# Transformer trunk: spatial gating, differential attention and two gated feed-forward layers

A Trainium2 kernel in Tile, and a series of changes to it. Each change is traced through the code, then its result is given.

The kernel keeps activations transposed in eight `xs` tiles of 128 by 1024 and splits fp32 operands into a high and a low F32R part, so that a product takes three matmuls into one PSUM bank. `ffn_up` forms 2 by 2 blocks of weights and activations and replaces eight block products by the seven products `B11`, `B21`, `T1`, `T2`, `T3`, `B22` and `T4`, with weights passing through `raw0`, `raw1` and `w1`. `Entry` adds each projection into `xt`, spills it to DRAM by DMA, squares it on the scalar engine, and makes a column sum and a broadcast `row` on the tensor engine. Data dependencies come from the accesses of each tile, and `T.order` adds `NoSync` edges that fix the order of issue along lists of noted instructions.

## The inputs

The reference program's inputs, by name, type and shape:

~~~text
x: float32 [1, 1024, 1024]
a_norm: float32 [1, 1024]
a_w_in: float32 [1, 1024, 2048]
a_v_norm: float32 [1, 1024]
a_w_sp: float32 [1, 8, 128, 128]
a_b_sp: float32 [1, 8, 128]
a_w_out: float32 [1, 1024, 1024]
ffn_norm: float32 [2, 1024]
ffn_w_gu: float32 [2, 1024, 5632]
ffn_w_down: float32 [2, 2816, 1024]
kv_norm: float32 [1024]
kv_w: float32 [1024, 2048]
b_norm: float32 [1, 1024]
b_w_q: float32 [1, 1024, 1024]
b_lambda: float32 [1, 4, 64]
b_subln: float32 [1, 128]
b_w_o: float32 [1, 1024, 1024]
final_norm: float32 [1024]
~~~

## The kernel

This version passes the check below. Parts that the changes do not touch are left out, as marked.

~~~python
import math
from contextlib import ExitStack, contextmanager
import concourse.bass as bass
import concourse.tile as tile
from concourse import mybir
from concourse.masks import make_identity
from concourse._compat import with_exitstack
F32 = mybir.dt.float32
F32R = mybir.dt.float32r
BF16 = mybir.dt.bfloat16
AF = mybir.ActivationFunctionType
ALU = mybir.AluOpType
PSUM = bass.MemoryType.PSUM
P = 128
D = 1024
S = 1024
KD = D // P
NT = S // P
FF = 2816
NF = FF // P
H = 8
EPS = 1e-6
BIG = 3.0e38
AHEAD = 700
MANUAL = {mybir.EngineType.PE}
LAM_INIT = 0.8 - 0.6 * math.exp(-0.3 * 1)
class Tensor:
    def __init__(self, tc, engine):
        self.tc, self.engine, self.kept = tc, engine, None
    def matmul(self, *args, **kw):
        return self._keep(self.engine.matmul(*args, **kw))
    def transpose(self, *args, **kw):
        return self._keep(self.engine.transpose(*args, **kw))
    def _keep(self, i):
        if self.kept is not None:
            self.kept.append(i.ins)
        return i
    @staticmethod
    def note(store, name, i):
        store.setdefault(name, []).append(i.ins)
    @contextmanager
    def keep(self, store, name):
        before = self.kept
        if name:
            self.kept = store.setdefault(name, [])
        yield
        self.kept = before
    def order(self, store, names):
        line = [i for n in names for i in store[n]]
        info = mybir.DependencyInfo(mybir.DependencyClass.NoSync, mybir.DependencyReason.DATA)
        for a, b in zip(line, line[1:]):
            self.tc.add_manual_dep(b, a.name, info, reason="order of issue")
@with_exitstack
def trunk(ctx, tc, out, x, a_norm, w_z, w_u, gv, w_spT, b_sp, w_out, ffn_norm, w_gu, w_down,
          kv_norm, w_k, w_v, b_norm, w_q, b_lambda, b_subln, w_o, final_norm):
    nc = tc.nc
    V, A, G = nc.vector, nc.scalar, nc.gpsimd
    T = Tensor(tc, nc.tensor)
    def pool(stack, name, bufs=1, **kw):
        return stack.enter_context(tc.tile_pool(name=name, bufs=bufs, reuse_waits="tile", **kw))
    def right(stack, name, bufs=1):
        return pool(stack, name, bufs, side="right")
    const = ctx.enter_context(tc.tile_pool(name="const", bufs=1))
    sm = pool(ctx, "small", 4)
    xs = pool(ctx, "xs", 8)
    ident = const.tile([P, P], F32, name="ident")
    make_identity(nc, ident)
    mhalf = const.tile([P, 1], F32, name="mhalf")
    V.memset(mhalf, -0.5)
    mean = const.tile([P, 1], F32, name="mean")
    V.memset(mean, 1.0 / D)
    junk = const.tile([P, P], BF16, name="junk")
    A.activation(junk[:, :1], mhalf, AF.Gelu_apprx_tanh)
    def col(ap, n, name):
        t = const.tile([P, n], F32, name=name)
        nc.sync.dma_start(out=t, in_=ap)
        return t
    def bcast(p, ap, name, n=D, **kw):
        t = p.tile([P, n], F32, name=name, **kw)
        nc.sync.dma_start(out=t, in_=ap.partition_broadcast(P))
        return t
    def new_x(src=None):
        ts = []
        for t in range(NT):
            ts.append(xs.tile([P, D], F32, name="x", tag="xs"))
            if src is not None:
                nc.sync.dma_start(out=ts[t], in_=src[t])
        return ts
    def rstd_of(ss, scale, name):
        m = sm.tile([P, 1], F32, name=name + "_m", tag="s_m")
        V.tensor_scalar(m, ss, scale, EPS, ALU.mult, ALU.add)
        r = sm.tile([P, 1], F32, name=name + "_r", tag="s_r")
        G.tensor_tensor(r, m, mhalf, op=ALU.pow)
        return r
    HALF = (slice(0, 512), slice(512, 1024))
    marks = {}
    class Norm:
        def __init__(self, c, acc, sq):
            self.c, self.n, self.acc, self.sq, self.parts = c, c.stop - c.start, acc, sq, []
        def add(self, x, last=False):
            part = self.acc if not self.parts else self.sq()
            A.activation(part, x[:, self.c], AF.Square)
            if not self.parts or last == "part":
                self.parts.append(part)
            else:
                return (V if last else G).tensor_tensor(self.acc, self.acc, part, op=ALU.add)
        def finish(self, col, row, name=None):
            nt = self.n // P
            with T.keep(line, name and name + ("col",)):
                for j in range(nt):
                    for i, p in enumerate(self.parts):
                        T.matmul(col[:, j:j + 1], p[:, j * P:j * P + P], mean, start=i == 0, stop=i == len(self.parts) - 1)
            m = sm.tile([P, 4], F32, name="nm4")
            i = V.tensor_scalar(m[:, :nt], col[:, :nt], EPS, None, ALU.add)
            if name:
                T.note(line, name + ("mean",), i)
            r = sm.tile([P, 4], F32, name="nr4")
            marks["pow"] = G.tensor_tensor(r[:, :nt], m[:, :nt], mhalf.broadcast_to([P, nt]), op=ALU.pow).ins
            with T.keep(line, name and name + ("row",)):
                for j in range(nt):
                    T.transpose(row[:, j * P:j * P + P], r[:, j:j + 1].broadcast_to([P, P]), ident)
            return r
    def scale(x, c, row, gain=None):
        n = c.stop - c.start
        if gain is None:
            return V.tensor_tensor(x[:, c], x[:, c], row[:, :n], op=ALU.mult)
        return V.scalar_tensor_tensor(x[:, c], x[:, c], gain, row[:, :n], ALU.mult, ALU.mult)
    def split(hi, lo, src):
        A.copy(hi, src)
        return V.tensor_tensor(lo, src, hi.bitcast(F32), op=ALU.subtract)
    def new_hT(*pools):
        hi, lo = [], []
        for h in range(2):
            hp = pools[h % len(pools)]
            hi.append(hp.tile([P, KD, 512], F32R, name="hT_hi", tag="hT"))
            lo.append(hp.tile([P, KD, 512], F32R, name="hT_lo", tag="hT"))
        return hi, lo
    class Pieces:
        def __init__(self, raw_pool, raw_tag, w_pools, pattern):
            self.raw, self.raw_tag, self.w, self.pattern, self.n = raw_pool, raw_tag, w_pools, pattern, 0
        def __call__(self, ap, gain=None, raw=None, parts=1):
            if raw is None:
                raw = self.raw.tile([P, 1024], F32, name="raw", tag=self.raw_tag)
# ... lines 144 to 147 left out
            hi = p.tile([P, 1024], F32R, name="w_hi")
            lo = p.tile([P, 1024], F32R, name="w_lo")
            if gain is None:
                for i in range(parts):
                    c = slice(i * 1024 // parts, (i + 1) * 1024 // parts)
                    split(hi[:, c], lo[:, c], raw[:, c])
            elif gain.shape[1] == 2:
                for k in range(2):
                    c = slice(k * 512, k * 512 + 512)
                    A.activation(hi[:, c], raw[:, c], AF.Copy, scale=gain[:, k:k + 1])
                    V.scalar_tensor_tensor(lo[:, c], raw[:, c], gain[:, k:k + 1], hi[:, c].bitcast(F32), ALU.mult, ALU.subtract)
            else:
                v = raw.rearrange("p (k c) -> p k c", c=P)
                G.tensor_tensor(v, v, gain.unsqueeze(2).broadcast_to([P, KD, P]), op=ALU.mult)
                split(hi, lo, raw)
            return hi, lo
    def mm3(ps, terms, name=None):
        n = len(terms)
        for i, ((ah, al), (bh, bl)) in enumerate(terms):
            with T.keep(line, name and name + (2 * i // n,)):
                T.matmul(ps, ah, bh, start=(i == 0), stop=False)
                T.matmul(ps, ah, bl, start=False, stop=False)
                T.matmul(ps, al, bh, start=False, stop=(i == n - 1))
    line = {}
    def proj_rows(mmp, hT, get_piece, ncb, post, name, skip=0):
        hi, lo = hT
        for cb in range(ncb):
            ws = [get_piece(cb, kp) for kp in range(4)]
            for t in range(0 if cb else skip, NT):
                h, c = t // 4, slice((t % 4) * P, (t % 4) * P + P)
                ps = mmp.tile([P, 512], F32, name="mm")
                terms = []
                for k in range(KD):
                    wh, wl = ws[k // 2]
                    cs = slice((k % 2) * 512, (k % 2) * 512 + 512)
                    terms.append(((hi[h][:, k, c], lo[h][:, k, c]), (wh[:, cs], wl[:, cs])))
                mm3(ps, terms, (name, cb, t))
                post(cb, t, ps)
# ... lines 186 to 192 left out
    def ffn_up(entry, layer, ascr):
        with ExitStack() as st:
            xt = entry.xt
            order = (("T1", "T2", "raw0", "raw1", "T4", "s", "w1", "S"), ("T3", "B22", "B21", "B11"))
            if layer:
                order = (("w1", "raw1", "raw0", "S", "B11", "T1", "T2", "B21"), ("T4", "s", "T3", "B22"))
            ps = {n: (pool, right)[side](st, f"g{n}{layer}", {"w1": 3, "s": 2}.get(n, 1)) for side in range(2) for n in order[side]}
            w1, op, sp, raw1, raw0 = (ps[n] for n in ("w1", "s", "S", "raw1", "raw0"))
            mmp = [pool(st, f"gmm{n}{layer}", 2, space=PSUM) for n in "ZYX"]
            hi, lo = {}, {}
            for n in ("B11", "B21", "T1", "T2", "B22", "T3", "T4"):
                p = ps[n]
                hi[n] = p.tile([P, 4, 512], F32R, name=n + "h")
                lo[n] = p.tile([P, 4, 512], F32R, name=n + "l")
            def put(n, k, src):
                T.note(line, ("lo", layer, n, k), split(hi[n][:, k], lo[n][:, k], src))
            h0, h1 = HALF
            def difference(name, to, a, b):
                T.note(line, ("d", layer) + name, (V if name == ("T2", 3) else G).tensor_tensor(to, a, b, op=ALU.subtract))
                return to
            sources = {
                "B11": lambda k: entry.scale(k, 0), "B21": lambda k: entry.scale(k + 4, 0), "B22": lambda k: xt[k + 4][:, h1],
                "T1": lambda k: difference(("T1", k), xt[k][:, h0], entry.scale(k, 1), xt[k][:, h0]),
                "T2": lambda k: difference(("T2", k), xt[k][:, h0], entry.scale(k + 4, 1), xt[k][:, h0]),
                "T3": lambda k: difference(("T3", k), xt[k][:, h1], xt[k + 4][:, h1], xt[k][:, h1]),
                "T4": lambda k: difference(("T4", k), xt[k + 4][:, h0], xt[k + 4][:, h0], xt[k][:, h0])}
            with tc.high_priority(offset=AHEAD):
                for n in ("B11", "B21", "T1", "T2"):
                    for k in range(4):
                        put(n, k, sources[n](k))
            if layer:
                names = [("scale", 1, 0, k) for k in range(KD)] + [("lo", 1, n, k) for n in ("B11", "B21") for k in range(4)]
                for i, m in zip((3, 7, 11, 14, 17), range(3, KD)):
                    names.insert(i, ("sum", 1, 1, m))
                T.order(line, names)
            n_w, n_raw = [0], [0]
            def weight(src, name):
                i = n_w[0]
                n_w[0] += 1
                if i < 12 or i % 7 < 2:
                    w = w1.tile([P, 2, 4, P], F32R, name="wg")
                else:
                    w = xs.tile([P, 2, 4, P], F32R, name="wg", tag="xs")
                T.note(line, name, split(w[:, 0], w[:, 1], src))
                return w
            def unit(j, gu, res):
                def product(ps, src, b, start):
                    w = weight(src, ("w", layer, j, gu, b))
                    for k in range(4):
                        with T.keep(line, (layer, j, gu, b, k)):
                            T.matmul(ps, w[:, 0, k], hi[b][:, k], start=start and k == 0, stop=False, skip_group_check=not start)
                            T.matmul(ps, w[:, 0, k], lo[b][:, k], start=False, stop=False, skip_group_check=not start)
                            T.matmul(ps, w[:, 1, k], hi[b][:, k], start=False, stop=k == 3, skip_group_check=not start)
                raw = (raw1 if n_raw[0] % 2 else raw0).tile([P, 2, 2, 4, P], F32, name="graw")
                n_raw[0] += 1
                nc.sync.dma_start(out=raw.rearrange("p a b k c -> p (a b k c)"), in_=w_gu[layer, j, gu])
                a11, a12, a21, a22 = raw[:, 0, 0], raw[:, 0, 1], raw[:, 1, 0], raw[:, 1, 1]
                s = {n: sp.tile([P, 4, P], F32, name=n) for n in ("S1", "S2", "S3", "S4")}
                T.note(line, ("S1", layer, j, gu), G.tensor_tensor(s["S1"], a21, a22, op=ALU.add))
                T.note(line, ("S2", layer, j, gu), G.tensor_tensor(s["S2"], s["S1"], a11, op=ALU.subtract))
                T.note(line, ("S4", layer, j, gu), G.tensor_tensor(s["S4"], a12, s["S2"], op=ALU.subtract))
                T.note(line, ("S3", layer, j, gu), G.tensor_tensor(s["S3"], a11, a21, op=ALU.subtract))
                Z, Y, X = (p.tile([P, 512], F32, name="mm") for p in mmp)
                def snap(name, src):
                    r = op.tile([P, 512], F32, name=f"{name}{gu}", bufs=2 - gu)
                    A.copy(r, src)
                    return r
                def second():
                    product(Y, a12, "B21", True)
                    T.note(line, ("c11", layer, j, gu), V.tensor_tensor(c11, c11, Y, op=ALU.add))
                product(X, a11, "B11", True)
                c11 = snap("c11", X)
                if j == 0:
                    yield
                    second()
                    yield
                product(Z, s["S1"], "T1", True)
                c22 = snap("c22", Z)
                if j == 0:
                    yield
                product(X, s["S2"], "T2", False)
                c12 = snap("c12", X)
                if j:
                    second()
                else:
                    yield
                product(X, s["S3"], "T3", False)
                V.tensor_tensor(c22, c22, X, op=ALU.add)
                if j == 0:
                    yield
                product(Z, s["S4"], "B22", False)
                V.tensor_tensor(c12, c12, Z, op=ALU.add)
                if j == 0:
                    yield
                product(X, a22, "T4", False)
                res += [c11, c12, X, c22]
            def gate(g):
                c11, c12, X, c22 = g
                c21 = op.tile([P, 512], F32, name="c210")
                for c in (c11, c22, c12):
                    A.activation(c, c, AF.Silu)
                A.activation(c21, X, AF.Silu)
                return c11, c12, c21, c22
            def finish(j, g, u):
                c11, c12, c21, c22 = g
                d11, d12, X, d22 = u
                for c, d, ch, h in ((c11, d11, j, 0), (c22, d22, j + NF // 2, 1), (c12, d12, j, 1), (c21, X, j + NF // 2, 0)):
                    V.tensor_tensor(c, c, d, op=ALU.mult)
                    nc.sync.dma_start(out=ascr[ch, :, h * 512:h * 512 + 512], in_=c)
            g, u = [], []
            first = [unit(0, 0, g), unit(0, 1, u)]
            names = entry.names
            for b in ("B11", "B21", "T1", "T2"):
                for gu in range(2):
                    with tc.high_priority(offset=2 * AHEAD):
                        next(first[gu])
                    names += [(layer, 0, gu, b, k) for k in range(4)]
            for gu, n in enumerate(("col", "row")):
                names.insert(names.index((layer, 0, layer or gu, "B11", 2 if gu else 3 - 3 * layer)) + 1, (f"x{layer}", 1, n))
            T.order(line, names)
            for n in ("T3", "B22", "T4"):
                for k in range(4):
                    put(n, k, sources[n](k))
                for gu in range(2):
                    next(first[gu], None)
            names = [("scale", layer, 1, k) for k in range(4)] + [("w", layer, 0, 0, "T1")]
            for k in range(4):
                names += [("lo", layer, "T1", k), ("scale", layer, 1, k + 4)]
            names.insert(-1, ("w", layer, 0, 1, "T1"))
            names += [("w", layer, 0, 0, "T2"), ("lo", layer, "T2", 0), ("d", layer, "T2", 3), ("lo", layer, "T2", 1)]
            names += [("c11", layer, 0, 0), ("lo", layer, "T2", 2), ("lo", layer, "T2", 3)]
            names += [("w", layer, 0, 1, "T2"), ("c11", layer, 0, 1)]
            for n in ("T3", "B22", "T4"):
                names += [("w", layer, 0, 0, n)] + [("lo", layer, n, k) for k in range(4)] + [("w", layer, 0, 1, n)]
            T.order(line, names)
            names = [("d", layer, "T1", k) for k in range(4)]
            names += [("S1", layer, 0, 1)]
            names += [("d", layer, "T2", k) for k in range(3)] + [("S2", layer, 0, 1)]
            names += [("d", layer, "T3", k) for k in range(4)] + [("S3", layer, 0, 1), ("S4", layer, 0, 1)]
            T.order(line, names + [("d", layer, "T4", k) for k in range(4)])
            gg = gate(g)
            finish(0, gg, u)
            for j in range(1, NF // 2):
# ... lines 336 to 341 left out
                finish(j, gg, u)
            T.order(line, [(layer, NF // 2 - 1, gu, b, half) for gu in range(2)
                           for b in ("B11", "T1", "T2", "B21", "T3", "B22", "T4") for half in range(4)])
    def ffn_down(layer, ascr, xscr, ending):
        half = NF // 2
        groups = ((0, 5), (5, 6))
        with ExitStack() as st:
            def padding(floats):
                pool(st, f"dpad{floats}{layer}").tile([P, floats], F32, name="pad")
# ... lines 351 to 367 left out
            def load(g, j0, n):
                ts = [p.tile([P, 6, k, 512], F32, name=f"t{i}") for i, (p, k) in enumerate(((t0_p, 2), (t1_p, 2), (t2_p, 2), (t3_p, 4)))]
                for q, part, h in ((0, 0, 0), (1, 0, 1), (3, 1, 1), (2, 1, 0)):
                    step = 3 if g or q else 1
                    for i in range(0, n, step):
                        e = min(i + step, n)
                        c = slice(part * half + j0 + i, part * half + j0 + e)
                        hs = slice(h * 512, h * 512 + 512)
                        for slot, src in enumerate((ascr[c], w_down[layer, c])):
                            last_load[0] = nc.sync.dma_start(out=ts[q][:, i:e, slot], in_=src[:, :, hs].rearrange("n p c -> p n c"))
                return ts
            def operands(pairs, name, keep=False):
                ops = []
                more = t1_p.tile([P, 3, 2, 2, 512], F32R, name="more", tag="t1") if keep else None
                for i, r in enumerate(pairs):
                    o = more[:, i] if keep and i < 3 else cp.tile([P, 2, 2, 512], F32R, name="comb")
                    A.copy(o[:, 0], r)
                    i = V.tensor_tensor(o[:, 1], r, o[:, 0].bitcast(F32), op=ALU.subtract)
                    T.note(line, name + ("lo",), i)
                    ops.append(o)
                return ops
            def multiply(ps, ops, a_first, start, c=slice(0, 512), whole=None, name=None):
                n = len(ops)
                whole = n if whole is None else whole
                a, b = (0, 1) if a_first else (1, 0)
                order = [(i, m) for i in range(whole) for m in range(4)] + [(i, m) for m in range(4) for i in range(whole, n)]
                for at, (i, m) in enumerate(order):
                    h, l = ops[i][:, 0], ops[i][:, 1]
# ... lines 396 to 400 left out
            def product(ps, pairs, a_first, start, name):
                name = ("product", layer, g, name)
                multiply(ps, operands(pairs, name), a_first, start, name=name)
            def after_lo(name, i, op):
                T.order({0: [line["product", layer, g, name, "lo"][i], op.ins]}, [0])
            def add(ps, half, cb, c=slice(0, 512), after=None, name=None):
                for m in range(4):
                    d = xt[cb * 4 + m][:, half * 512 + c.start:half * 512 + c.stop]
                    i = V.tensor_tensor(d, d, ps[m][:, c], op=ALU.add)
                    if name:
                        T.note(line, ("add", layer, g, name, m), i)
                    if after:
                        after(cb * 4 + m)
            four = lambda p: [p[m].tile([P, 512], F32, name="d") for m in range(4)]
            xt = None
            for g, (j0, n) in enumerate(groups):
# ... lines 417 to 422 left out
                X = four(px)
                product(X, [t0[:, i] for i in range(n)], True, True, 0)
                add(X, 0, 0)
                Z = four(pz)
# ... lines 427 to 447 left out
                if not last:
# ... lines 449 to 451 left out
                    Y = four(pz)
# ... lines 453 to 460 left out
                Y = four(pz)
# ... lines 462 to 474 left out
                for q, c in enumerate(end.cols):
                    multiply(X, ops, True, False, c, 0 if q else n - 3, ("down", layer, q))
                    add(X, 1, 0, c, note(1, q), ("last", q))
                    if q:
                        end.scale(q)
                    end.finish(1 + q)
                end.scale(len(end.cols))
                if layer:
                    def adds(q):
                        x, a = ([(n, m) for m in range(4)] for n in (("add", 1, g, ("last", q)), ("acc", 1, q)))
                        r = [x[0], x[1], a[0], x[2], a[1], x[3], a[2], a[3]]
                        return [n + (m,) for n, m in r if n + (m,) in line]
                    names = [("gscale", 1, 0, k) for k in range(NT)]
                    for k in range(5, NT):
                        at = names.index(("gscale", 1, 0, k - 2))
                        names[at:at] = [("acc", 1, q, k) for q in range(2)]
                    T.order(line, names)
                    T.order(line, [("operands", 1, "lo")] + adds(0) + adds(1))
                    first = line["dscale", 1]
                    T.order({0: line["acc", 1, 1, 2] + first[:2] + line["down", 1, 2, "mean"] + first[2:] + line["dscale", 2]}, [0])
            return xt
    class Ending:
        def __init__(self, xt, pool, psum, place, layer, cols, spill=None, gain=None):
            self.xt, self.psum, self.place, self.layer, self.cols, self.spill, self.gain = xt, psum, place, layer, cols, spill, gain
            self.pool = pool
            if len(cols) > 1:
                y = place.tile([P, len(cols), NT, 256], F32, name="y", tag="t2")
                self.y = [y[:, i] for i in range(len(cols))]
            acc = pool.tile([P, 2, 512], F32, name="acc", tag="acc", bufs=1)
            sq = self.sq = lambda: pool.tile([P, 512], F32, name="sq", tag="sq")
            self.norms, self.rows = [Norm(HALF[0], acc[:, 0], sq)], {}
            for c in cols:
                self.norms.append(Norm(slice(512 + c.start, 512 + c.stop), acc[:, 1, c], lambda n=c.stop - c.start: sq()[:, :n]))
        def add(self, half, k, q=None):
            norms = self.norms[1:] if half else self.norms[:1]
            for j in range(len(norms)) if q is None else [q]:
                n = norms[j]
                if self.spill is not None:
                    marks["spill"] = nc.sync.dma_start(out=self.spill[k, :, n.c], in_=self.xt[k][:, n.c]).ins
                last = half and (k == 3 or len(self.cols) > 1 and k < 4)
                i = n.add(self.xt[k], "part" if k == 3 and q and q == len(self.cols) - 1 else last)
                if half and i:
                    T.note(line, ("acc", self.layer, j, k), i)
            if half == 0 and k == 3:
                marks["first"] = marks.get("spill")
        def finish(self, i):
            banks = (1, 2) if i == 1 and self.spill is None else (0, 3)
            cp, self.rows[i] = (self.psum[b].tile([P, 512], F32, name="dn", tag="d") for b in banks)
            self.norms[i].finish(cp, self.rows[i], ("down", self.layer, i))
        def pregain(self, i, ks):
            for k in ks:
                x = self.xt[k][:, self.norms[i].c]
                A.activation(x, x, AF.Copy, scale=self.gain[:, k:k + 1])
        def scale(self, i):
            c, row = self.norms[i].c, self.rows[i]
            n = c.stop - c.start
            own = () if i else range(NT)
            if self.spill is None and i:
                own = (6, 7)
            if own:
                near = self.sq() if self.spill is not None else self.pool.tile([P, 512], F32, name="near", bufs=1)
                A.copy(near[:, :n], row[:, :n])
            y = self.y[i - 1][:, :, :n] if self.gain is not None and i else None
            for k in range(NT):
                x = self.xt[k][:, c]
                to = x if y is None else y[:, k]
                if k in own:
                    T.note(line, ("gscale", self.layer, i, k), G.tensor_tensor(to, x, near[:, :n], op=ALU.mult))
                elif self.gain is None:
                    V.tensor_tensor(to, x, row[:, :n], op=ALU.mult)
                else:
                    T.note(line, ("dscale", i), V.scalar_tensor_tensor(to, x, self.gain[:, k:k + 1], row[:, :n], ALU.mult, ALU.mult))
                if self.spill is None:
                    if y is None:
# ... lines 549 to 551 left out
    class Entry:
        def __init__(self, layer, xt, norms, spill, col, row):
            self.layer, self.xt, self.norms, self.spill, self.col, self.row = layer, xt, norms, spill, col, row
            self.n, self.rows, self.names = [0, 0], {}, []
        def post(self, h, m, ps):
            x = self.xt[m]
            T.note(line, ("sum", self.layer, h, m), V.tensor_tensor(x[:, HALF[h]], x[:, HALF[h]], ps, op=ALU.add))
            nc.sync.dma_start(out=self.spill[m, :, HALF[h]], in_=x[:, HALF[h]])
            self.n[h] += 1
            self.norms[h].add(x, last=self.n[h] == KD)
        def finish(self, h):
            self.rows[h] = self.row(h)
            self.norms[h].finish(self.col(h), self.rows[h], (f"x{self.layer}", h))
        def scale(self, k, h):
            T.note(line, ("scale", self.layer, h, k), scale(self.xt[k], HALF[h], self.rows[h], fgains[self.layer][:, k:k + 1]))
            return self.xt[k][:, HALF[h]]
    first = ExitStack()
    with ExitStack() as front:
# ... lines 570 to 578 left out
        pool(front, "fpad").tile([P, 512], F32, name="pad")
# ... lines 580 to 582 left out
        xt = [xs.tile([P, S], F32, name="x", tag="xs") for _ in range(NT)]
        def load_x(k, h):
            nc.sync.dma_start(out=xt[k][:, HALF[h]], in_=x_v[k, :, HALF[h]])
        def split_x(k, h):
            A.activation(hT[0][h][:, k], xt[k][:, HALF[h]], AF.Copy, scale=ag[:, k:k + 1])
            V.scalar_tensor_tensor(hT[1][h][:, k], xt[k][:, HALF[h]], ag[:, k:k + 1], hT[0][h][:, k].bitcast(F32), ALU.mult, ALU.subtract)
        sq = lambda: up.tile([P, 512], F32, name="sq", tag="u")
        norms = [Norm(HALF[h], tp.tile([P, 512], F32, name=f"acc{h}", tag=("vh", "vl")[h]), sq) for h in range(2)]
# ... lines 591 to 600 left out
        rz, rrow = [], gp.tile([P, S], F32, name="rrow")
        def rows_of(h):
            c, r = (rowp.tile([P, 512], F32, name="row") for _ in range(2))
            rz.append(norms[h].finish(c, r))
            A.copy(rrow[:, HALF[h]], r)
        rows_of(0)
        for k in range(KD):
# ... lines 608 to 613 left out
        wsp_raw = rawp.tile([P, 1024], F32, name="raw")
# ... lines 615 to 619 left out
        sp = gp.tile([P, H, 2, P], F32R, name="sp")
        split(sp[:, :, 0], sp[:, :, 1], wsp_raw.rearrange("p (g c) -> p g c", c=P))
        z = [zp.tile([P, 4, D], F32, name="z") for _ in range(2)]
        def spatial(h):
            for g in range(H):
                gs = slice(g * P, g * P + P)
                vh = tp.tile([P, 4, P], F32R, name="vh")
                vl = tp.tile([P, 4, P], F32R, name="vl")
                split(vh, vl, z[h][:, :, gs])
                ps = scp.tile([P, 4, 2, P], F32, name="sc")
# ... lines 630 to 635 left out
        def post_z(cb, t, ps):
            h, cs = t // 4, slice(cb * 512, cb * 512 + 512)
            zt = z[h][:, t % 4]
            A.activation(zt[:, cs], ps, AF.Gelu_apprx_tanh, scale=rz[h][:, t % 4:t % 4 + 1])
            if cb:
                st6 = sm.tile([P, 2, 6], F32, name="st6")
                for j in range(2):
                    V.bn_stats(st6[:, j], zt[:, j * 512:(j + 1) * 512])
                mv = sm.tile([P, 2], F32, name="mv")
# ... lines 645 to 649 left out
        pss = [mmp.tile([P, 512], F32, name="mm") for _ in range(4)]
# ... lines 651 to 662 left out
        def both_halves(w, act, post, name):
            order = (4, 5, 6, 7, 0, 1, 2, 3)
            kept = {}
            for h in range(2):
                for n, m in enumerate(order if not h else (3, 2, 1, 0, 7, 6, 5, 4)):
                    if h == 0 or n >= 3:
                        kept[m] = piece(w[m])
                    wh, wl = kept[m]
                    ps = mmp.tile([P, 512], F32, name="mm")
                    mm3(ps, [((wh[:, k * P:k * P + P], wl[:, k * P:k * P + P]), (act[0][h][:, k], act[1][h][:, k]))
                             for k in range(KD)], name and (name, h, m))
                    post(h, m, ps)
        def post_u(h, g, ps):
            gs = slice(g * P, g * P + P)
            u = up.tile([P, 512], F32, name="u")
# ... lines 678 to 681 left out
            if done[h] == H:
                for n in range(2):
                    uz[n].append(hp[h].tile([P, KD, 512], F32R, name=f"uz{n}", tag="hT"))
# ... lines 685 to 690 left out
        acc = zp.tile([P, 2, 512], F32, name="acc", tag="z")
        norms = [Norm(HALF[h], acc[:, h], sq) for h in range(2)]
        tr = lambda h: rowp.tile([P, 512], F32, name="row")
        to_ffn = Entry(0, xt, norms, xscr[0], tr, tr)
        def post_out(h, m, ps):
            to_ffn.post(h, m, ps)
            if h and m == 2:
                to_ffn.finish(0)
# ... lines 699 to 709 left out
    with ExitStack() as mid:
# ... lines 711 to 714 left out
        with ExitStack() as att:
# ... lines 716 to 719 left out
            with ExitStack() as st:
# ... lines 721 to 728 left out
                def post_v(cb, t, ps):
                    vt = tp.tile([P, 4, 2, P], F32R, name="vt")
                    split(vt[:, :, 0], vt[:, :, 1], ps.rearrange("p (h c) -> p h c", c=P))
                    G.dma_start(out=vscr[cb * 4:cb * 4 + 4, :, t].rearrange("h p c -> p h c"), in_=vt.rearrange("p h a c -> p h (a c)"))
                def v_piece(cb, kp):
                    with tc.issue_after(marks["spill" if cb else "first"]):
                        return piece(w_v[cb, kp], kvg[:, 2 * kp:2 * kp + 2])
# ... lines 736 to 748 left out
            lam4 = ep.tile([P, 512], F32, name="E00", bufs=2)
            G.dma_start(out=lam4[:, :256], in_=b_lambda.partition_broadcast(P))
            ls = const.tile([P, 2], F32, name="ls")
# ... lines 752 to 754 left out
            le = const.tile([P, 2], F32, name="le")
            A.activation(le, ls, AF.Exp)
            nlam = const.tile([P, 1], F32, name="nlam")
# ... lines 758 to 760 left out
            subg = const.tile([P, 1], F32, name="subg")
            V.tensor_scalar(subg, sub, 1.0 - LAM_INIT, None, ALU.mult)
            def proj_stream():
                for h in range(H):
                    K = [kp_.tile([P, S], F32R, name=f"K{m}") for m in range(2)]
                    Vt = kp_.tile([P, NT, 2 * P], F32R, name="Vt")
                    nc.gpsimd.dma_start(out=Vt, in_=vscr[h])
                    Q = []
                    heads.append((K, Vt, Q))
                    for part in range(4):
# ... lines 771 to 773 left out
                        ps = mmp.tile([P, 512], F32, name="mm")
# ... lines 775 to 781 left out
                        q = [qp.tile([P, 2, 512], F32R, name=f"Q{m}") for m in range(2)] if kind else None
# ... lines 783 to 799 left out
            def get_w(h, kind):
                if h < H and (h, kind) not in weights:
                    src, g = ((w_k, kvg), (w_q, bg))[kind]
                    with tc.issue_after(marks["spill"]):
                        weights[h, kind] = piece(src[h], g)
                return weights.get((h, kind))
# ... lines 806 to 808 left out
            def bias_of(h):
                if biases[h] is None:
                    bias = xs.tile([P, S], F32, name="bias", tag="xs")
# ... lines 812 to 821 left out
            class Block:
                shared = {}
                def __init__(self, h, qb):
                    self.h, self.qb, self.half, self.qq = h, qb, qb // 4, qb % 4
                    self.L = (qb + 1) * P
                    self.E = [None, None]
                    if self.qq == 0:
                        Block.shared[h, self.half] = (op.tile([P, 4, P], F32, name="on"), sm.tile([P, 4], F32, name="s0"),
                                                      sm.tile([P, 4], F32, name="so"))
                    self.on4, self.s0, self.so = Block.shared[h, self.half]
                def scores(self, m):
                    K, _, Q = heads[self.h]
# ... lines 834 to 842 left out
                    if m == 0:
                        self.s1 = sm.tile([P, 1], F32, name="s1", tag="s_s1")
                    acc = self.s1 if m else self.s0[:, qq:qq + 1]
                    if self.half:
                        Em = xs.tile([P, S], F32, name="E", tag="xs")
                    else:
                        Em = ep.tile([P, 512], F32, name=f"E{m}0")
                    nm = None
                    for a, b in cuts:
                        n = max(b - a, 256)
                        ps = scp.tile([P, 512], F32, name="sc")
                        T.matmul(ps[:, :n], Q[self.half][m][:, 0, qs], K[m][:, a:a + n], start=True, stop=False)
                        T.matmul(ps[:, :n], Q[self.half][m][:, 1, qs], K[m][:, a:a + n], start=False, stop=True)
                        nm2 = sm.tile([P, 1], F32, name="nm", tag="s_nm")
# ... lines 857 to 862 left out
                def combine(self):
                    L, qq, E = self.L, self.qq, self.E
                    cc = sm.tile([P, 1], F32, name="cc", tag="s_cc")
                    V.reciprocal(self.s1, self.s1)
                    V.scalar_tensor_tensor(cc, self.s0[:, qq:qq + 1], nlam, self.s1, ALU.mult, ALU.mult)
                    V.scalar_tensor_tensor(E[0][:, :L], E[1][:, :L], cc, E[0][:, :L], ALU.mult, ALU.add)
                def transposes(self):
                    self.aT = []
                    nblk = self.qb + 1
                    for j in range(0, nblk, 4):
                        nb = min(4, nblk - j)
                        ps = trp.tile([P, 512], F32, name="tr")
                        for k in range(nb):
                            T.transpose(ps[:, k * P:(k + 1) * P], self.E[0][:, (j + k) * P:(j + k + 1) * P], ident)
                        ah = atp.tile([P, 512], F32R, name="aT_hi")
                        al = atp.tile([P, 512], F32R, name="aT_lo")
# ... lines 879 to 882 left out
                def values(self):
                    Vt = heads[self.h][1]
                    po = po_p.tile([P, 512], F32, name="po")
# ... lines 886 to 895 left out
                def norm(self):
                    on4, s0, so = self.on4, self.s0, self.so
                    e2 = sm.tile([P, 4], F32, name="e2")
                    V.scalar_tensor_tensor(e2, s0, EPS, s0, ALU.mult, ALU.mult)
                    V.scalar_tensor_tensor(e2, so, 1.0 / P, e2, ALU.mult, ALU.add)
                    r = sm.tile([P, 4], F32, name="r4")
                    G.tensor_tensor(r, e2, mhalf.broadcast_to([P, 4]), op=ALU.pow)
                    for qq in range(4):
                        A.activation(on4[:, qq], on4[:, qq], AF.Copy, scale=r[:, qq:qq + 1])
                def output(self, direct=None):
                    oT = trp.tile([P, 512], F32, name="tr")
# ... lines 907 to 911 left out
                    else:
                        oh = self.on4.rearrange("p a b -> p (a b)").bitcast(F32R)
                        ol = op.tile([P, 512], F32R, name="ol", bufs=1)
# ... lines 915 to 920 left out
            def out_terms(o, ws, h, m):
                r = []
                for hh in range(4):
                    wh, wl = ws[hh // 2]
                    cs = slice((hh % 2) * 512 + (m % 4) * P, (hh % 2) * 512 + (m % 4) * P + P)
                    r.append(((wh[:, cs], wl[:, cs]), (o[0][:, hh, HALF[h]], o[1][:, hh, HALF[h]])))
                return r
            def out_stream():
                xa = [kp_.tile([P, 2, 512], F32, name=f"xa{m}", tag=f"K{m}") for m in range(2)]
                n = 0
                for cb in range(2):
                    for m in range(4 * cb, 4 * cb + 4):
                        for h in range(2):
# ... lines 934 to 936 left out
                            ps = mmp.tile([P, 512], F32, name="mm")
# ... lines 938 to 949 left out
            def fill(n, h):
                for _ in range(n):
                    next(tail if h == H - 1 else stream, None)
            per_slot = (2, 3, 3, 4, 4, 5, 6, 5)
            tail_slot = (6, 6, 7, 8, 8, 9, 10, 10)
            with tc.manual_schedule(engines=MANUAL):
# ... lines 956 to 965 left out
                for i, (h, qb) in enumerate(blocks):
                    if (h, qb) in ((H - 2, 2), (H - 2, 6)):
                        wo_a[0].append(piece(w_o[0, qb // 4]))
                    if (h, qb) == (H - 2, 5):
                        for n in range(2):
                            o_a.append(hp[0].tile([P, 4, S], F32R, name=f"oa{n}", tag="hT"))
                        for n in range(8):
                            G.dma_start(out=o_a[n % 2][:, n // 2], in_=oscr[n % 2, :, n // 2])
                    if (h, qb) == (H - 1, 0):
                        for n in range(2):
                            o_b.append(hp[1].tile([P, 4, S], F32R, name=f"ob{n}", tag="hT"))
# ... lines 977 to 998 left out
                    if qb == 7:
                        get_w(h + 2, 1)
                    if todo and i >= todo[0][0]:
                        todo.pop(0)[1].output()
                    prev, cur = cur, nxt
# ... lines 1004 to 1008 left out
            for h in range(2):
                for m in range(KD):
                    nc.sync.dma_start(out=xt[m][:, HALF[h]], in_=xscr[2][m, :, HALF[h]])
            ws = []
            for cb in range(2):
                raw = kp_.tile([P, 2, 1024], F32, name="wo_raw", tag="Vt")
                for kp in range(2):
                    ws.append(piece(w_o[cb, kp + 2], raw=raw[:, kp]))
            acc = qp.tile([P, 2, 512], F32, name="acc", tag="Q0")
            sq = lambda: qp.tile([P, 512], F32, name="sq", tag="Q1")
            norms = [Norm(HALF[h], acc[:, h], sq) for h in range(2)]
            to_ffn = Entry(1, xt, norms, xscr[3], lambda h: trp.tile([P, 512], F32, name="tr"),
                           lambda h: po_p.tile([P, 512], F32, name="po"))
            names = []
            for h in range(2):
                if h:
                    with T.keep(line, ("x1", "last")):
                        prev.output()
                    names.append(("x1", "last"))
                for m in range(KD):
                    ps = (mmp, trp)[m % 2].tile([P, 512], F32, name=("mm", "tr")[m % 2])
                    with T.keep(line, ("x1", h, m)):
                        mm3(ps, out_terms(o_b, ws[2 * (m // 4):2 * (m // 4) + 2], h, m))
                    names.append(("x1", h, m))
                    to_ffn.post(h, m, ps)
                    if h and m == 1:
                        to_ffn.finish(0)
                    if (h, m) == (0, 3):
                        A.activation(junk[:, :1], xt[m][:, :1], AF.Silu)
            to_ffn.finish(1)
            for i, n in enumerate(("col", "row")):
                names.insert(names.index(("x1", 1, 1 + i)) + 1, ("x1", 0, n))
            to_ffn.names = names
    ffn_up(to_ffn, 1, ascr[1])
    second.close()
    fg = col(final_norm, KD, "fg")
    ffn_down(1, ascr[1], xscr[3], lambda *a: Ending(*a, 1, [slice(0, 256), slice(256, 512)], gain=fg))
def _layout(i):
    import numpy as np
    def rows(w):
        n = w.shape[1] // 512
        return w.reshape(4, 2, P, n, 512).transpose(3, 0, 2, 1, 4).reshape(n, 4, P, 1024)
    def cols(w):
        n = w.shape[1] // P
        return w.reshape(KD, P, n, P).transpose(2, 1, 0, 3).reshape(n, P, 1024)
# ... lines 1054 to 1068 left out
def kernel(**inputs):
    import concourse.bacc as bacc
    from concourse.bass_utils import run_bass_kernel_spmd
    arrays = _layout(inputs)
    nc = bacc.Bacc("TRN2", target_bir_lowering=False, num_devices=1)
    aps = {n: nc.dram_tensor("in_" + n, a.shape, mybir.dt.from_np(a.dtype), kind="ExternalInput").ap()
           for n, a in arrays.items()}
    out = nc.dram_tensor("out_y", (D, S), F32, kind="ExternalOutput").ap()
    with tile.TileContext(nc, schedule_with_timeline_sim=True) as tc:
        trunk(tc, out, **aps)
    r = run_bass_kernel_spmd(nc, [{"in_" + n: a for n, a in arrays.items()}], core_ids=[0])
    return r.results[0]["out_y"].T.reshape(1, S, D)
~~~

## The check

Each version is built for the chip and then run in the instruction-level simulator with its race detector on. The run must end, and the outputs must be finite and agree with the reference within bounds. A version can fail by a data race (a PSUM bank conflict among them), a semaphore race, a deadlock, NaN or inf, wrong values, a read of memory that it has not written, or a refusal by the build. The simulator fills memory that was never written with NaN and refuses most reads of bytes that still belong to an earlier tile. Tile gives a tile its slot at its first write; tiles of one tag take their slots in the order in which the code first writes them, while other ready work may be reordered; a deadlock over slots is found when the kernel is built.

## Change 1, to the kernel above

~~~diff
--- before.py
+++ after.py
@@ -220,11 +220,6 @@
                 for n in ("B11", "B21", "T1", "T2"):
                     for k in range(4):
                         put(n, k, sources[n](k))
-            if layer:
-                names = [("scale", 1, 0, k) for k in range(KD)] + [("lo", 1, n, k) for n in ("B11", "B21") for k in range(4)]
-                for i, m in zip((3, 7, 11, 14, 17), range(3, KD)):
-                    names.insert(i, ("sum", 1, 1, m))
-                T.order(line, names)
             n_w, n_raw = [0], [0]
             def weight(src, name):
                 i = n_w[0]
~~~

The change drops the layer-1 `T.order` call in `ffn_up` that fixed the issue order of the `scale`, `lo` and late `sum` instructions. Two things are to be checked: whether the sums that free the `mmp` and `trp` banks can still issue under every order open to the scheduler, and whether each in-place `scale` of `xt` still follows its square, its spill DMA and its `row`.

The removed list named 21 vector instructions: eight `scale(k, 0)`, eight `lo` of `B11` and `B21`, and the sums of `h` 1 for `m` 3 to 7. A sum waits for its own `mm3` and for earlier accesses of `x[:, HALF[h]]`. The scales write columns 0 to 511, these sums columns 512 to 1023. A scale needs `("x1", 0, "row")`, which rests on the sums of `h` 0. No sum has a scale or a `lo` among its predecessors, so each frees its bank under any vector order. First writes of `mm` and `tr` are tensor work, which `entry.names` orders.

`post(0, k)` emits the spill `dma_start` and the `Square` before `ffn_up` emits `scale(k, 0)` on the same columns, which gives write-after-read edges from both. `finish(0)` writes `self.rows[0]` before the scale reads it. These edges come from the accesses; the removed ones were `NoSync` edges beside them. The later lists look up `scale` and `lo` keys that are noted where the instructions are made.

Verdict: it passes the check.

Result: the version passed the check.

## Change 2, on top of change 1

~~~diff
--- before.py
+++ after.py
@@ -550,7 +550,7 @@
             self.n, self.rows, self.names = [0, 0], {}, []
         def post(self, h, m, ps):
             x = self.xt[m]
-            T.note(line, ("sum", self.layer, h, m), V.tensor_tensor(x[:, HALF[h]], x[:, HALF[h]], ps, op=ALU.add))
+            V.tensor_tensor(x[:, HALF[h]], x[:, HALF[h]], ps, op=ALU.add)
             nc.sync.dma_start(out=self.spill[m, :, HALF[h]], in_=x[:, HALF[h]])
             self.n[h] += 1
             self.norms[h].add(x, last=self.n[h] == KD)
@@ -1026,13 +1026,13 @@
                         mm3(ps, out_terms(o_b, ws[2 * (m // 4):2 * (m // 4) + 2], h, m))
                     names.append(("x1", h, m))
                     to_ffn.post(h, m, ps)
-                    if h and m == 1:
+                    if h and m == 0:
                         to_ffn.finish(0)
                     if (h, m) == (0, 3):
                         A.activation(junk[:, :1], xt[m][:, :1], AF.Silu)
             to_ffn.finish(1)
             for i, n in enumerate(("col", "row")):
-                names.insert(names.index(("x1", 1, 1 + i)) + 1, ("x1", 0, n))
+                names.insert(names.index(("x1", 1, 2 * i)) + 1, ("x1", 0, n))
             to_ffn.names = names
     ffn_up(to_ffn, 1, ascr[1])
     second.close()
~~~

The change stops noting the `sum` instructions, calls `to_ffn.finish(0)` after `m == 0`, and places its `col` and `row` work after `("x1", 1, 0)` and `("x1", 1, 2)`. Two things are to be checked: whether the `tr` tiles are first written in one order by code and by `names`, and whether no remaining `T.order` reads a `sum` key.

In code `prev.output()` takes its `tr` tile first, `m == 0` takes an `mm` tile, and `finish(0)` then takes a `tr` tile through `self.col(0)`, first written by the matmul noted `("x1", 0, "col")`. The `tr` tiles of `m` 1, 3, 5 and 7 and of `finish(1)` follow. In `names`, `2 * i` is 0 and 2, so the list runs `("x1", "last")`, `("x1", 1, 0)`, `("x1", 0, "col")`, `("x1", 1, 1)`, `("x1", 1, 2)`, `("x1", 0, "row")`, `("x1", 1, 3)`. Both orders put `col` before `m` 1. The column sum reads squares of half 0 only, complete after `(0, 7)`, so it waits for no later product.

`order` looks up `store[n]`, so a missing key would stop the build. The printed lists name `scale`, `w`, `lo`, `d`, `c11`, `S1` to `S4`, `product`, `operands`, `add`, `acc`, `gscale`, `dscale`, `down` and matmul keys. None names `sum`; the list that did is absent from the version it starts from. `post` emits the same add, ordered by its accesses.

Verdict: it passes the check.

Result: the version passed the check.

## Change 3, to the kernel above

~~~diff
--- before.py
+++ after.py
@@ -308,7 +308,7 @@
                         next(first[gu])
                     names += [(layer, 0, gu, b, k) for k in range(4)]
             for gu, n in enumerate(("col", "row")):
-                names.insert(names.index((layer, 0, layer or gu, "B11", 2 if gu else 3 - 3 * layer)) + 1, (f"x{layer}", 1, n))
+                names.insert(names.index((layer, 0, gu, "B11", 3 - gu)) + 1, (f"x{layer}", 1, n))
             T.order(line, names)
             for n in ("T3", "B22", "T4"):
                 for k in range(4):
@@ -1031,7 +1031,7 @@
                         mm3(ps, out_terms(o_b, ws[2 * (m // 4):2 * (m // 4) + 2], h, m))
                     names.append(("x1", h, m))
                     to_ffn.post(h, m, ps)
-                    if h and m == 1:
+                    if h and m == 0:
                         to_ffn.finish(0)
                     if (h, m) == (0, 3):
                         A.activation(junk[:, :1], xt[m][:, :1], AF.Silu)
~~~

The change gives both layers the same insertion points for `(f"x{layer}", 1, ...)` and calls `to_ffn.finish(0)` after `m == 0`. Two things are to be checked: whether the `tr` tiles of `finish(0)` and of `m == 1` are first written in the same order by code and by `names`, and whether `("x1", 1, "row")` still precedes the products that depend on it.

With `m == 0` the code emits `finish(0)` before the `mm3` of `m == 1`. `col(0)` and `m == 1` both take a tile named `tr` from `trp`, so the first write of the `col` tile must come first. The lines that build `names` keep `("x1", 1, 1 + i)`, which puts `("x1", 0, "col")` behind `("x1", 1, 1)`. The products of `m` 1 wait for the `col` matmul by the order within the tag, and the `col` matmul waits for them by `T.order`.

All feed-forward products of layer 1 stand behind this circle. The weights of `B11` for both units and of `B21` for the first fill `w1`'s 3 slots; the fourth weight waits. Without row 0 the eight `x` tiles hold all 8 `xs` slots, so weight 12, for `T4`, gets none and its read of `a22` stays outstanding. Each `graw` pool has one slot, held by its unit of `j` 0, and the loads for `j` 1 never start.

At the second place `3 - gu` gives 3 and 2: `("x1", 1, "row")` follows `(1, 0, 1, "B11", 2)`, ahead of `T1`, the first user of half 1's row. The fault is the `tr` order alone.

Verdict: it deadlocks.

Result: the version deadlocked.

~~~text
DeadlockException: Deadlock detected!
Tile graw_13266 (needed by I-13267, InstDMACopy from kernel.py::248) is waiting for a slot of tag 'graw' (without tag= or offset=, a tile's tag is its name) of pool 'graw01' (bufs=1); all of that tag's slots are held by graw_12967.
Tile graw_13398 (needed by I-13399, InstDMACopy from kernel.py::248) is waiting for a slot of tag 'graw' (without tag= or offset=, a tile's tag is its name) of pool 'graw11' (bufs=1); all of that tag's slots are held by graw_12997.
Tile wg_13043 (needed by I-13044, InstTensorCopy from kernel.py::129) is waiting for a slot of tag 'wg' (without tag= or offset=, a tile's tag is its name) of pool 'gw11' (bufs=3); all of that tag's slots are held by wg_12980, wg_13010, wg_13027.
[cut]
~~~
